# A change to a kernel

A Trainium2 kernel in Tile. Each change is traced through the code before it is run; then its result is given, and at the end why.

## The inputs

From the reference program:

~~~python
D_MODEL = 1024
BATCH = 1
SEQ = 1024
DEPTH = 2
N_HEADS = 8
N_KV_HEADS = 2
HEAD_DIM = 64
ATTN_WIDTH = N_HEADS * HEAD_DIM
KV_WIDTH = N_KV_HEADS * HEAD_DIM
WINDOW = 128
ROT_DIM = HEAD_DIM // 4
ROPE_THETA = 500000.0
HGRN_HEADS = 4
HGRN_HEAD_DIM = 128
HGRN_WIDTH = HGRN_HEADS * HGRN_HEAD_DIM
CHUNK = 64
NORM_EPS = 1e-6
MASK_VALUE = -1e30
SPLITS = (ATTN_WIDTH, KV_WIDTH, KV_WIDTH, ATTN_WIDTH,
          HGRN_WIDTH, HGRN_WIDTH, HGRN_WIDTH, HGRN_WIDTH,
          D_MODEL, D_MODEL)
IN_WIDTH = 2 * ATTN_WIDTH + 2 * KV_WIDTH + 4 * HGRN_WIDTH + 2 * D_MODEL
kernel_name = 'hybrid_swa_sink_hgrn2_gated_merge'
_drawn_inputs = setup_inputs
def setup_inputs(seed: int = 0) -> dict:
    key = jax.random.key(seed)
    ks = jax.random.split(key, 12)
    f32 = jnp.float32
    x = jax.random.normal(ks[0], (BATCH, SEQ, D_MODEL), f32)
    offsets = jax.random.randint(ks[1], (BATCH, 1), 0, 1024, dtype=jnp.int32)
    positions = (jnp.arange(SEQ, dtype=jnp.int32)[None, :] + offsets).astype(jnp.int32)
    norm_w = 1.0 + 0.02 * jax.random.normal(ks[2], (DEPTH, D_MODEL), f32)
    w_in = jax.random.normal(ks[3], (DEPTH, D_MODEL, IN_WIDTH), f32) * D_MODEL ** -0.5
    attn_sinks = 0.5 * jax.random.normal(ks[4], (DEPTH, N_HEADS), f32)
    hgrn_norm_w = 1.0 + 0.02 * jax.random.normal(ks[5], (DEPTH, HGRN_HEAD_DIM), f32)
    w_up_attn = jax.random.normal(ks[6], (DEPTH, ATTN_WIDTH, D_MODEL), f32) * ATTN_WIDTH ** -0.5
    w_up_hgrn = jax.random.normal(ks[7], (DEPTH, HGRN_WIDTH, D_MODEL), f32) * HGRN_WIDTH ** -0.5
    w_out = jax.random.normal(ks[8], (DEPTH, D_MODEL, D_MODEL), f32) * D_MODEL ** -0.5
    lb_logits = 0.1 * jax.random.normal(ks[9], (DEPTH, HGRN_WIDTH), f32)
    final_norm_w = 1.0 + 0.02 * jax.random.normal(ks[10], (D_MODEL,), f32)
    return {'x': x, 'positions': positions, 'norm_w': norm_w, 'w_in': w_in,
            'attn_sinks': attn_sinks, 'hgrn_norm_w': hgrn_norm_w, 'w_up_attn': w_up_attn,
            'w_up_hgrn': w_up_hgrn, 'w_out': w_out, 'lb_logits': lb_logits,
            'final_norm_w': final_norm_w}
def setup_inputs(seed=0):
    import zlib
    import numpy as np
    out = dict(_drawn_inputs(seed))
    spreads = {}
    factors = {'norm_w': 4.126,
     'attn_sinks': 27.08,
     'hgrn_norm_w': 6.191,
     'lb_logits': 8.0,
     'final_norm_w': 8.545}
    for name, (base, spread) in spreads.items():
        noise = np.random.default_rng([zlib.crc32(name.encode()), seed]).standard_normal(out[name].shape)
        drawn = base * np.exp(spread * noise) if base else spread * noise
        out[name] = __import__('jax').numpy.asarray(drawn.astype(out[name].dtype))
    for name, factor in factors.items():
        out[name] = (out[name] * factor).astype(out[name].dtype)
    return out
~~~

## The kernel

This version passes the check below.

~~~python
import math
from contextlib import ExitStack
import numpy as np
import concourse.bass as bass
import concourse.tile as tile
from concourse import mybir
from concourse._compat import with_exitstack
F32 = mybir.dt.float32
F32R = mybir.dt.float32r
I32 = mybir.dt.int32
AF = mybir.ActivationFunctionType
ALU = mybir.AluOpType
AX = mybir.AxisListType
P = 128
T = 1024
D = 1024
DEPTH = 2
NB = T // P
KT = D // P
NH = 8
HD = 64
NHG = 4
EPS = 1e-6
THETA = 500000.0
HALF = 8
IN_W = 5376
OQ, OKV, OZ, OQH, OF, OI, OG, OGA, OGH = 0, 512, 768, 1280, 1792, 2304, 2816, 3328, 4352
NLOW = 5
NSLOT = 36
@with_exitstack
def trunk_kernel(ctx, tc, x, positions, norm_w, w_in, attn_sinks, hgrn_norm_w, w_up_attn,
                 w_up_hgrn, w_out, lb_logits, final_norm_w, c_ident, c_band, c_diag, c_lev,
                 c_freq, out):
    nc = tc.nc
    V, S, G, PE = nc.vector, nc.scalar, nc.gpsimd, nc.tensor
    cp = ctx.enter_context(tc.tile_pool(name="cp", bufs=1))
    wp = ctx.enter_context(tc.tile_pool(name="wp", bufs=2))
    sp = ctx.enter_context(tc.tile_pool(name="sp", bufs=NSLOT))
    ap_ = ctx.enter_context(tc.tile_pool(name="ap", bufs=2))
    st = ctx.enter_context(tc.tile_pool(name="st", bufs=4))
    dp = ctx.enter_context(tc.tile_pool(name="dp", bufs=1, space=bass.MemoryType.DRAM))
    pj = ctx.enter_context(tc.tile_pool(name="pj", bufs=3, space=bass.MemoryType.PSUM))
    ps = ctx.enter_context(tc.tile_pool(name="ps", bufs=5, space=bass.MemoryType.PSUM))
    def slot(shape, name, dt=F32):
        return sp.tile(shape, dt, tag="slot", name=name)
    def bank(shape, name):
        return ps.tile(shape, F32, tag="bank", name=name)
    def bcast_row(row, nm, eng):
        t = slot([P, D], nm)
        eng.dma_start(t, row.rearrange("(o d) -> o d", o=1).broadcast_to([P, D]))
        return t
    xns = []
    wraws = {}
    for b in range(NB):
        xn = slot([P, D], f"x_{b}")
        nc.sync.dma_start(xn, x[0, b * P:(b + 1) * P])
        xns.append(xn)
        if b == 0:
            wb = bcast_row(norm_w[0], "nw_0", nc.sync)
            ident = cp.tile([P, P], F32, name="ident")
            nc.sync.dma_start(ident, c_ident)
        if b % 2:
            raw = wp.tile([P, KT, P], F32, tag="wraw", name=f"wr_z0_{b // 2}")
            c0 = OZ + (b // 2) * P
            nc.sync.dma_start(raw, w_in[0][:, c0:c0 + P].rearrange("(k p) c -> p k c", p=P))
            wraws[b // 2] = raw
    xd = dp.tile([T, D], F32, name="xd")
    def rsqrt(ssum, n, scale, nm):
        ms = st.tile([P, n], F32, tag=f"ms{n}", name=f"ms_{nm}")
        V.tensor_scalar(out=ms, in0=ssum, scalar1=scale, scalar2=EPS, op0=ALU.mult, op1=ALU.add)
        yi = st.tile([P, n], I32, tag=f"yi{n}", name=f"yi_{nm}")
        V.tensor_scalar(out=yi, in0=ms.bitcast(I32), scalar1=1, scalar2=None, op0=ALU.logical_shift_right)
        y = st.tile([P, n], F32, tag=f"y{n}", name=f"y_{nm}")
        V.tensor_scalar(out=y.bitcast(I32), in0=yi, scalar1=-1.0, scalar2=float(0x5F3759DF),
                        op0=ALU.mult, op1=ALU.add)
        t = st.tile([P, n], F32, tag=f"yt{n}", name=f"yt_{nm}")
        for _ in range(3):
            V.tensor_tensor(out=t, in0=y, in1=y, op=ALU.mult)
            V.scalar_tensor_tensor(out=t, in0=t, scalar=-0.5, in1=ms, op0=ALU.mult, op1=ALU.mult)
            V.scalar_tensor_tensor(out=y, in0=t, scalar=1.5, in1=y, op0=ALU.add, op1=ALU.mult)
        return y
    def split_w(raw, nm, k=KT):
        hi = wp.tile([P, k, P], F32R, tag="whi", name=f"whi_{nm}")
        lo = wp.tile([P, k, P], F32R, tag="wlo", name=f"wlo_{nm}")
        S.copy(hi, raw)
        V.tensor_tensor(out=lo, in0=raw, in1=hi.bitcast(F32), op=ALU.subtract)
        return hi, lo
    def chunk(w, c0, nm, k=KT):
        raw = wp.tile([P, k, P], F32, tag="wraw", name=f"wr_{nm}")
        nc.sync.dma_start(raw, w[:, c0:c0 + P].rearrange("(k p) c -> p k c", p=P))
        return split_w(raw, nm, k)
    def proj3(acc, terms):
        n = len(terms)
        for i, (lh, ll, rh, rl) in enumerate(terms):
            PE.matmul(acc, lhsT=ll, rhs=rh, start=i == 0, stop=False)
            PE.matmul(acc, lhsT=lh, rhs=rl, start=False, stop=False)
            PE.matmul(acc, lhsT=lh, rhs=rh, start=False, stop=i == n - 1)
    class HT:
        def __init__(self, nm):
            self.hi = [[slot([P, 2, 512], f"hh_{nm}_{a}_{j}", F32R) for j in range(KT // 2)] for a in range(2)]
            self.lo = [[slot([P, 2, 512], f"hl_{nm}_{a}_{j}", F32R) for j in range(KT // 2)] for a in range(2)]
        def half(self, a, k):
            return self.hi[a][k // 2][:, k % 2], self.lo[a][k // 2][:, k % 2]
        def block(self, b, k):
            a, o = b // 4, (b % 4) * P
            h, l = self.half(a, k)
            return h[:, o:o + P], l[:, o:o + P]
    def norm_scale(xn, wb, nm, dst, pool=True):
        ss = st.tile([P, 1], F32, tag="ss1", name=f"ss_{nm}")
        jk = ap_.tile([P, D], F32, tag="junk", name=f"jk_{nm}", bufs=1)
        S.activation(jk, xn, AF.Square, accum_out=ss)
        r = rsqrt(ss, 1, 1.0 / D, nm)
        if pool:
            G.tensor_tensor(out=dst, in0=xn, in1=wb, op=ALU.mult)
            V.tensor_scalar(out=dst, in0=dst, scalar1=r, scalar2=None, op0=ALU.mult)
        else:
            V.scalar_tensor_tensor(out=dst, in0=xn, scalar=r, in1=wb, op0=ALU.mult, op1=ALU.mult)
    def norm_block(xn, wb, hT, b, nm, pool=True):
        xs = slot([P, D], f"xs_{nm}")
        norm_scale(xn, wb, nm, xs, pool)
        a, o = b // 4, (b % 4) * P
        for g in range(2):
            tp = bank([P, 4, P], f"tp_{nm}_{g}")
            for j in range(4):
                k = 4 * g + j
                PE.transpose(tp[:, j], xs[:, k * P:(k + 1) * P], ident)
            for j in range(2):
                kp = 2 * g + j
                hi = hT.hi[a][kp][:, :, o:o + P]
                S.copy(hi, tp[:, 2 * j:2 * j + 2])
                V.tensor_tensor(out=hT.lo[a][kp][:, :, o:o + P], in0=tp[:, 2 * j:2 * j + 2],
                                in1=hi.bitcast(F32), op=ALU.subtract)
    def projA(w, c0, hT, nm, use, raw=None, first=False):
        wh, wl = chunk(w, c0, nm) if raw is None else split_w(raw, nm)
        for a, o, n in ([(0, 0, 256), (0, 256, 256), (1, 0, 512)] if first else [(0, 0, 512), (1, 0, 512)]):
            acc = pj.tile([P, n], F32, tag="pj", name=f"pj_{nm}_{a}_{o}")
            terms = []
            for k in range(KT):
                h, l = hT.half(a, k)
                terms.append((wh[:, k], wl[:, k], h[:, o:o + n], l[:, o:o + n]))
            proj3(acc, terms)
            use(a, slice(o, o + n), slice(a * 512 + o, a * 512 + o + n), acc)
    def split_rows(w, c0, n, nm):
        g = 1024 // n
        res = {}
        for k in range(0, KT, g):
            raw = wp.tile([P, g, n], F32, tag="wraw", name=f"wr_{nm}_{k}")
            nc.sync.dma_start(raw, w[k * P:(k + g) * P, c0:c0 + n].rearrange("(k p) c -> p k c", p=P))
            hi = slot([P, g, n], f"wh_{nm}_{k}", F32R)
            lo = slot([P, g, n], f"wl_{nm}_{k}", F32R)
            S.copy(hi, raw)
            V.tensor_tensor(out=lo, in0=raw, in1=hi.bitcast(F32), op=ALU.subtract)
            for j in range(g):
                res[k + j] = (hi[:, j], lo[:, j])
        return res
    hT = HT("0")
    for b in range(NB):
        norm_block(xns[b], wb, hT, b, f"n0_{b}", b % 2 == 1)
    band = cp.tile([P, 2 * P], F32, name="band")
    nc.sync.dma_start(band, c_band)
    mdiag = cp.tile([P, 32], F32, name="mdiag")
    nc.sync.dma_start(mdiag, c_diag)
    mlev = cp.tile([P, NLOW, 32], I32, name="mlev")
    nc.sync.dma_start(mlev, c_lev)
    freq = cp.tile([P, HALF], F32, name="freq")
    nc.sync.dma_start(freq, c_freq)
    posi = cp.tile([P, NB], I32, name="posi")
    nc.sync.dma_start(posi, positions.rearrange("o (b p) -> p (o b)", p=P))
    sink = cp.tile([P, DEPTH, NH], F32, name="sink")
    nc.sync.dma_start(sink, attn_sinks.rearrange("(o l) h -> o l h", o=1).broadcast_to([P, DEPTH, NH]))
    hnw = cp.tile([P, DEPTH], F32, name="hnw")
    nc.sync.dma_start(hnw, hgrn_norm_w.rearrange("l p -> p l"))
    lbl = cp.tile([P, DEPTH, NHG], F32, name="lbl")
    nc.sync.dma_start(lbl, lb_logits.rearrange("l (h p) -> p l h", p=P))
    lbm = cp.tile([P, NHG], F32, name="lbm")
    V.tensor_tensor(out=lbm, in0=lbl[:, 0], in1=lbl[:, 1], op=ALU.max)
    lbe = cp.tile([P, DEPTH, NHG], F32, name="lbe")
    for l in range(DEPTH):
        V.tensor_tensor(out=lbe[:, l], in0=lbl[:, l], in1=lbm, op=ALU.subtract)
    S.activation(lbe, lbe, AF.Exp)
    lbs = cp.tile([P, NHG], F32, name="lbs")
    V.tensor_tensor(out=lbs, in0=lbe[:, 0], in1=lbe[:, 1], op=ALU.add)
    V.reciprocal(lbs, lbs)
    lsm = cp.tile([P, DEPTH, NHG], F32, name="lsm")
    for l in range(DEPTH):
        V.tensor_tensor(out=lsm[:, l], in0=lbe[:, l], in1=lbs, op=ALU.mult)
    lb = cp.tile([P, DEPTH, NHG], F32, name="lb")
    V.tensor_tensor(out=lb[:, 0], in0=lsm[:, 0], in1=lsm[:, 0], op=ALU.subtract)
    lbc = cp.tile([P, NHG], F32, name="lbc")
    V.tensor_tensor(out=lbc, in0=lsm[:, 0], in1=lsm[:, 1], op=ALU.add)
    V.tensor_tensor(out=lb[:, 1], in0=lbc, in1=lsm[:, 0], op=ALU.subtract)
    oml = cp.tile([P, DEPTH, NHG], F32, name="oml")
    V.tensor_scalar(out=oml, in0=lb, scalar1=-1.0, scalar2=1.0, op0=ALU.mult, op1=ALU.add)
    posf = cp.tile([P, NB], F32, name="posf")
    V.tensor_copy(posf, posi)
    ang = cp.tile([P, NB, HALF], F32, name="ang")
    for b in range(NB):
        V.tensor_scalar(out=ang[:, b], in0=freq, scalar1=posf[:, b:b + 1], scalar2=None, op0=ALU.mult)
    nrn = cp.tile([P, NB, HALF], F32, name="nrn")
    big = 1.5 * 2.0 ** 23
    V.tensor_scalar(out=nrn, in0=ang, scalar1=1.0 / (2.0 * math.pi), scalar2=None, op0=ALU.mult)
    V.tensor_scalar(out=nrn, in0=nrn, scalar1=big, scalar2=None, op0=ALU.add)
    V.tensor_scalar(out=nrn, in0=nrn, scalar1=-big, scalar2=None, op0=ALU.add)
    rest = 2.0 * math.pi
    for bits in (2, 8, 8, 24):
        if bits == 24:
            c = float(np.float32(rest))
        else:
            e = math.floor(math.log2(rest))
            q = 2.0 ** (e - (7 if bits == 8 else 7))
            c = math.floor(rest / q) * q
        V.scalar_tensor_tensor(out=ang, in0=nrn, scalar=-c, in1=ang, op0=ALU.mult, op1=ALU.add)
        rest -= c
    V.tensor_scalar(out=ang, in0=ang, scalar1=3.1415925, scalar2=-3.1415925, op0=ALU.min, op1=ALU.max)
    cosd = cp.tile([P, NB, 2, HALF], F32, name="cosd")
    sind = cp.tile([P, NB, 2, HALF], F32, name="sind")
    S.activation(sind[:, :, 1], ang, AF.Sin)
    S.activation(nrn, ang, AF.Sin, scale=0.5)
    V.tensor_scalar(out=sind[:, :, 0], in0=sind[:, :, 1], scalar1=-1.0, scalar2=None, op0=ALU.mult)
    V.tensor_tensor(out=nrn, in0=nrn, in1=nrn, op=ALU.mult)
    for j in range(2):
        V.tensor_scalar(out=cosd[:, :, j], in0=nrn, scalar1=-2.0, scalar2=1.0, op0=ALU.mult, op1=ALU.add)
    scTs = []
    for j in range(2):
        t = cp.tile([P, NB, P], F32, name=f"scT{j}")
        G.memset(t, 0.0)
        scTs.append(t)
    for L in range(DEPTH):
        wi = w_in[L]
        zs = [[slot([P, 2, 512], f"z_{L}_{a}_{j}") for j in range(2)] for a in range(2)]
        for j in range(4):
            def use_z(a, o, t, acc, j=j):
                S.activation(zs[a][j // 2][:, j % 2, o], acc, AF.Silu)
            projA(wi, OZ + j * P, hT, f"z{L}_{j}", use_z, raw=wraws[j] if L == 0 else None, first=L == 0)
        wq = split_rows(wi, OQ, 512, f"q{L}")
        wkv = split_rows(wi, OKV, 256, f"kv{L}")
        prev = None
        for b in range(NB):
            nm = f"{L}_{b}"
            accq = pj.tile([P, 512], F32, tag="pj", name=f"pq_{nm}")
            acck = pj.tile([P, 256], F32, tag="pj", name=f"pk_{nm}")
            hb = [hT.block(b, k) for k in range(KT)]
            proj3(accq, [hb[k] + wq[k] for k in range(KT)])
            proj3(acck, [hb[k] + wkv[k] for k in range(KT)])
            qk = ap_.tile([P, 12, HD], F32, tag="qk", name=f"qk_{nm}")
            S.activation(qk[:, 0:8], accq.rearrange("p (h d) -> p h d", h=8), AF.Copy, scale=HD ** -0.5)
            for r in range(2):
                V.tensor_copy(qk[:, 8:12].rearrange("p (g r) d -> p g r d", g=2)[:, :, r],
                              acck[:, 0:128].rearrange("p (g d) -> p g d", g=2))
            vv = ap_.tile([P, 2, HD], F32, tag="vv", name=f"vv_{nm}", bufs=3)
            V.tensor_copy(vv, acck[:, 128:256].rearrange("p (g d) -> p g d", g=2))
            t1 = ap_.tile([P, 12, 16], F32, tag="t1", name=f"t1_{nm}")
            t2 = ap_.tile([P, 12, 16], F32, tag="t2", name=f"t2_{nm}")
            cb = cosd[:, b].rearrange("p j f -> p (j f)").unsqueeze(1).broadcast_to([P, 12, 16])
            G.tensor_tensor(out=t1, in0=qk[:, :, 0:16], in1=cb, op=ALU.mult)
            for j in range(2):
                sb = sind[:, b, j].unsqueeze(1).broadcast_to([P, 12, HALF])
                G.tensor_tensor(out=t2[:, :, j * 8:j * 8 + 8], in0=qk[:, :, 8 - j * 8:16 - j * 8], in1=sb,
                                op=ALU.mult)
            G.tensor_tensor(out=qk[:, :, 0:16], in0=t1, in1=t2, op=ALU.add)
            qT = ap_.tile([P, 4, P], F32, tag="qT", name=f"qT_{nm}")
            kT = ap_.tile([P, 2, P], F32, tag="kT", name=f"kT_{nm}", bufs=3)
            tp = bank([P, 4, P], f"tq_{nm}")
            for j in range(4):
                PE.transpose(tp[:, j], qk[:, 2 * j:2 * j + 2].rearrange("p h d -> p (h d)"), ident)
            S.copy(qT, tp)
            tp = bank([P, 2, P], f"tk_{nm}")
            for j in range(2):
                PE.transpose(tp[:, j], qk[:, 8 + 2 * j:10 + 2 * j].rearrange("p h d -> p (h d)"), ident)
            V.tensor_copy(kT, tp)
            parts = [0, 1] if b else [1]
            k0 = 0 if b else P
            mx = st.tile([P, NH], F32, tag="mx", name=f"mx_{nm}")
            ng = st.tile([P, NH], F32, tag="ng", name=f"ng_{nm}")
            sm = st.tile([P, NH], F32, tag="sm", name=f"sm_{nm}")
            es = st.tile([P, NH], F32, tag="es", name=f"es_{nm}")
            pts = []
            prs = [slot([P, 4, 2 * P], f"pr_{nm}_{g}") for g in range(2)]
            for g in range(2):
                scs = [bank([P, 2, 2 * P], f"sc_{nm}_{g}_{r}") for r in range(2)]
                for i in range(2):
                    for pt in parts:
                        for r in range(2):
                            rows = slice(r * HD, (r + 1) * HD)
                            PE.matmul(scs[r][:, i, pt * P:(pt + 1) * P], lhsT=qT[rows, 2 * g + i],
                                      rhs=(kT if pt else prev[0])[rows, g], start=True, stop=True)
                for i in range(2):
                    for r in range(2):
                        h = 4 * g + 2 * i + r
                        V.tensor_tensor_reduce(out=prs[g][:, h % 4, k0:], in0=scs[r][:, i, k0:], in1=band[:, k0:],
                                               scale=1.0, scalar=sink[:, L, h:h + 1], op0=ALU.add, op1=ALU.max,
                                               accum_out=mx[:, h:h + 1])
            V.tensor_scalar(out=ng, in0=mx, scalar1=-1.0, scalar2=None, op0=ALU.mult)
            V.tensor_tensor(out=es, in0=sink[:, L], in1=ng, op=ALU.add)
            S.activation(es, es, AF.Exp)
            for h in range(NH):
                pr = prs[h // 4][:, h % 4, k0:]
                S.activation(pr, pr, AF.Exp, bias=ng[:, h:h + 1], accum_out=sm[:, h:h + 1])
            V.tensor_tensor(out=sm, in0=sm, in1=es, op=ALU.add)
            V.reciprocal(sm, sm)
            for h in range(NH):
                pr = prs[h // 4][:, h % 4, k0:]
                V.tensor_scalar(out=pr, in0=pr, scalar1=sm[:, h:h + 1], scalar2=None, op0=ALU.mult)
            av = bank([P, 4, P], f"av_{nm}")
            for g in range(2):
                pT = slot([P, 2, 2, 2, P], f"pT_{nm}_{g}")
                for pt in parts:
                    tp = bank([P, 2, 2, P], f"tp_{nm}_{g}_{pt}")
                    for j in range(4):
                        PE.transpose(tp[:, j % 2, j // 2], prs[g][:, j, pt * P:(pt + 1) * P], ident)
                    if pt:
                        S.copy(pT[:, pt], tp)
                    else:
                        V.tensor_copy(pT[:, pt], tp)
                pts.append(pT)
            for g in range(2):
                for i, pt in enumerate(parts):
                    for r in range(2):
                        PE.matmul(av[r * HD:(r + 1) * HD, 2 * g:2 * g + 2].rearrange("p h q -> p (h q)"),
                                  lhsT=(vv if pt else prev[1])[:, g],
                                  rhs=pts[g][:, pt, r].rearrange("p h q -> p (h q)"),
                                  start=i == 0, stop=i == len(parts) - 1)
            o = (b % 4) * P
            for j in range(2):
                z = zs[b // 4][j][:, :, o:o + P]
                V.tensor_tensor(out=z, in0=av[:, 2 * j:2 * j + 2], in1=z, op=ALU.mult)
            prev = (kT, vv)
        bt = [[None] * 2 for _ in range(2)]
        for h in range(NHG):
            nm = f"{L}_{h}"
            f1 = slot([P, T], f"f1_{nm}")
            R = slot([P, T], f"R_{nm}")
            Q = slot([P, T], f"Q_{nm}")
            gs = slot([P, T], f"gs_{nm}")
            def use_f(a, o, t, acc):
                S.activation(f1[:, t], acc, AF.Sigmoid)
                S.activation(R[:, t], acc, AF.Sigmoid, scale=-1.0)
            def use_q(a, o, t, acc):
                S.activation(Q[:, t], acc, AF.Silu)
            def use_g(a, o, t, acc):
                S.activation(gs[:, t], acc, AF.Silu)
            projA(wi, OF + h * P, hT, f"f{nm}", use_f)
            projA(wi, OQH + h * P, hT, f"qh{nm}", use_q)
            if h == 0:
                wis = split_rows(wi, OI, 512, f"i{L}")
                it = [slot([P, NB, P], f"i_{L}_{j}") for j in range(NHG)]
                for b in range(NB):
                    acc = pj.tile([P, 512], F32, tag="pj", name=f"pi_{L}_{b}")
                    proj3(acc, [hT.block(b, k) + wis[k] for k in range(KT)])
                    for j in range(NHG):
                        if j % 2:
                            S.copy(it[j][:, b], acc[:, j * P:(j + 1) * P])
                        else:
                            V.tensor_copy(it[j][:, b], acc[:, j * P:(j + 1) * P])
            V.tensor_scalar(out=f1, in0=f1, scalar1=oml[:, L, h:h + 1], scalar2=lb[:, L, h:h + 1],
                            op0=ALU.mult, op1=ALU.add)
            V.tensor_scalar(out=R, in0=R, scalar1=oml[:, L, h:h + 1], scalar2=None, op0=ALU.mult)
            def low(lv):
                for c in range(NB):
                    for q in range(4):
                        o = c * P + q * 32
                        PE.matmul(lv[q * 32:(q + 1) * 32, c], lhsT=R[:, o:o + 32], rhs=Q[:, o:o + 32],
                                  start=True, stop=True)
            tab = slot([P, T], f"tab_{nm}")
            F = f1
            off = 0
            def grow(hh):
                nonlocal F, off
                n = T // (2 * hh)
                Fv = F[:, 0:2 * n].rearrange("p (n j) -> p n j", j=2)
                Qv = Q.rearrange("p (n j e) -> p n j e", j=2, e=hh)
                Rv = R.rearrange("p (n j e) -> p n j e", j=2, e=hh)
                V.tensor_tensor(out=Qv[:, :, 1], in0=Qv[:, :, 1], in1=Fv[:, :, 0:1].broadcast_to([P, n, hh]),
                                op=ALU.mult)
                V.tensor_tensor(out=Rv[:, :, 0], in0=Rv[:, :, 0], in1=Fv[:, :, 1:2].broadcast_to([P, n, hh]),
                                op=ALU.mult)
                Fn = tab[:, off:off + n]
                V.tensor_tensor(out=Fn, in0=Fv[:, :, 0], in1=Fv[:, :, 1], op=ALU.mult)
                off += n
                F = Fn
            acc = ap_.tile([P, NB, 32], F32, tag="acc", name=f"acc_{nm}")
            lvs = bank([P, 2, NB, 32], f"lv_{nm}_0")
            low(lvs[:, 0])
            V.tensor_tensor(out=Q, in0=Q, in1=f1, op=ALU.mult)
            V.tensor_tensor(out=acc, in0=lvs[:, 0], in1=mdiag.unsqueeze(1).broadcast_to([P, NB, 32]), op=ALU.mult)
            for lv in range(NLOW):
                j = (lv + 1) % 2
                if j == 0:
                    lvs = bank([P, 2, NB, 32], f"lv_{nm}_{lv + 1}")
                low(lvs[:, j])
                V.copy_predicated(acc, mlev[:, lv].unsqueeze(1).broadcast_to([P, NB, 32]), lvs[:, j])
                grow(1 << lv)
            scT = scTs[h % 2]
            for q in range(4):
                G.tensor_copy(scT[q * 32:(q + 1) * 32, :, q * 32:(q + 1) * 32], acc[q * 32:(q + 1) * 32])
            l32 = bank([P, NB, 32], f"l32_{nm}")
            for c in range(NB):
                for q in (0, 2):
                    o = c * P + q * 32
                    PE.matmul(l32[q * 32:(q + 1) * 32, c], lhsT=R[:, o:o + 32], rhs=Q[:, o + 32:o + 64],
                              start=True, stop=True)
            for q in (0, 2):
                S.copy(scT[q * 32:(q + 1) * 32, :, (q + 1) * 32:(q + 2) * 32], l32[q * 32:(q + 1) * 32])
            grow(32)
            l64 = bank([P, NB, 64], f"l64_{nm}")
            for c in range(NB):
                o = c * P
                PE.matmul(l64[0:64, c], lhsT=R[:, o:o + 64], rhs=Q[:, o + 64:o + 128], start=True, stop=True)
            S.copy(scT[0:64, :, 64:128], l64[0:64])
            grow(64)
            kn = slot([P, NB, P], f"kn_{nm}")
            for g in range(2):
                tp = bank([P, 4, P], f"tn_{nm}_{g}")
                for j in range(4):
                    PE.transpose(tp[:, j], R[:, (4 * g + j) * P:(4 * g + j + 1) * P], ident)
                S.copy(kn[:, 4 * g:4 * g + 4], tp)
            SS = slot([P, NB, P], f"S_{nm}")
            for g in range(2):
                kv = bank([P, 4, P], f"kv_{nm}_{g}")
                n = 4 if g == 0 else 3
                for j in range(n):
                    c = 4 * g + j
                    PE.matmul(kv[:, j], lhsT=kn[:, c], rhs=it[h][:, c], start=True, stop=True)
                for j in range(n):
                    c = 4 * g + j
                    if c == 0:
                        V.tensor_copy(SS[:, 1], kv[:, 0])
                    else:
                        V.scalar_tensor_tensor(out=SS[:, c + 1], in0=SS[:, c], scalar=F[:, c:c + 1],
                                               in1=kv[:, j], op0=ALU.mult, op1=ALU.add)
            ot = slot([P, NB, P], f"o_{nm}")
            so = st.tile([P, NB], F32, tag="so", name=f"so_{nm}")
            pos_ = []
            for g in range(2):
                po = bank([P, 4, P], f"po_{nm}_{g}")
                for j in range(4):
                    c = 4 * g + j
                    PE.matmul(po[:, j], lhsT=scT[:, c], rhs=it[h][:, c], start=True, stop=c == 0)
                    if c:
                        PE.matmul(po[:, j], lhsT=Q[:, c * P:(c + 1) * P], rhs=SS[:, c], start=False, stop=True)
                S.copy(ot[:, 4 * g:4 * g + 4], po)
                sq = ap_.tile([P, 4, P], F32, tag="junk", name=f"sq_{nm}_{g}", bufs=1)
                S.activation(sq, ot[:, 4 * g:4 * g + 4], AF.Square)
                V.tensor_reduce(out=so[:, 4 * g:4 * g + 4], in_=sq, axis=AX.X, op=ALU.add)
            ro = rsqrt(so, NB, 1.0 / P, f"o{nm}")
            V.tensor_tensor(out=ot, in0=ot, in1=ro.unsqueeze(2).broadcast_to([P, NB, P]), op=ALU.mult)
            projA(wi, OG + h * P, hT, f"g{nm}", use_g)
            for a in range(2):
                if h % 2 == 0:
                    bt[a][h // 2] = slot([P, 2, 512], f"b_{L}_{a}_{h // 2}")
                tp = bank([P, 4, P], f"tb_{nm}_{a}")
                for j in range(4):
                    PE.transpose(tp[:, j], ot[:, 4 * a + j], ident)
                V.scalar_tensor_tensor(out=bt[a][h // 2][:, h % 2], in0=tp.rearrange("p j q -> p (j q)"),
                                       scalar=hnw[:, L:L + 1], in1=gs[:, a * 512:(a + 1) * 512],
                                       op0=ALU.mult, op1=ALU.mult)
        def split_act(src, nm):
            res = []
            for a in range(2):
                row = []
                for j in range(2):
                    hi = slot([P, 2, 512], f"{nm}h_{a}_{j}", F32R)
                    lo = slot([P, 2, 512], f"{nm}l_{a}_{j}", F32R)
                    S.copy(hi, src[a][j])
                    V.tensor_tensor(out=lo, in0=src[a][j], in1=hi.bitcast(F32), op=ALU.subtract)
                    row.append((hi, lo))
                res.append(row)
            return res
        def up(a, m, wh, wl, src, dst, nm):
            acc = pj.tile([P, 512], F32, tag="pj", name=f"pu_{nm}")
            proj3(acc, [(wh[:, k], wl[:, k], src[a][k // 2][0][:, k % 2], src[a][k // 2][1][:, k % 2])
                        for k in range(4)])
            S.copy(dst, acc)
        asp = split_act(zs, f"a{L}")
        u1 = []
        for m in range(KT):
            u = slot([P, T], f"u1_{L}_{m}")
            wh, wl = chunk(w_up_attn[L], m * P, f"ua{L}_{m}", 4)
            for a in range(2):
                up(a, m, wh, wl, asp, u[:, a * 512:(a + 1) * 512], f"ua{L}_{m}_{a}")
            u1.append(u)
        bsp = split_act(bt, f"b{L}")
        u2 = [[slot([P, 2, 512], f"u2_{L}_{a}_{j}") for j in range(4)] for a in range(2)]
        for a in range(2):
            for m in range(KT):
                wh, wl = chunk(w_up_hgrn[L], m * P, f"uh{L}_{a}_{m}", 4)
                up(a, m, wh, wl, bsp, u2[a][m // 2][:, m % 2], f"uh{L}_{m}_{a}")
        mg = [[None] * KT for _ in range(2)]
        for m in range(KT):
            def use_a(a, o, t, acc, m=m):
                g = slot([P, 512], f"sa_{L}_{m}_{a}")
                S.activation(g, acc, AF.Sigmoid)
                uu = u1[m][:, a * 512:(a + 1) * 512]
                G.tensor_tensor(out=uu, in0=uu, in1=g, op=ALU.mult)
            def use_h(a, o, t, acc, m=m):
                g = slot([P, 512], f"sh_{L}_{m}_{a}")
                S.activation(g, acc, AF.Sigmoid)
                V.tensor_tensor(out=g, in0=g, in1=u2[a][m // 2][:, m % 2], op=ALU.mult)
                V.tensor_tensor(out=g, in0=g, in1=u1[m][:, a * 512:(a + 1) * 512], op=ALU.add)
                t = slot([P, 2, 512], f"mg_{L}_{m}_{a}", F32R)
                S.copy(t[:, 0], g)
                V.tensor_tensor(out=t[:, 1], in0=g, in1=t[:, 0].bitcast(F32), op=ALU.subtract)
                mg[a][m] = t
            projA(wi, OGA + m * P, hT, f"ga{L}_{m}", use_a)
            projA(wi, OGH + m * P, hT, f"gh{L}_{m}", use_h)
        last = L == DEPTH - 1
        def load_wo(n, nm):
            return split_rows(w_out[L], n * 512, 512, f"o{L}_{n}_{nm}")
        def out_part(b, n, wo, xn):
            acc = pj.tile([P, 512], F32, tag="pj", name=f"po_{L}_{b}_{n}")
            a, o = b // 4, (b % 4) * P
            proj3(acc, [(mg[a][k][:, 0, o:o + P], mg[a][k][:, 1, o:o + P]) + wo[k]
                        for k in range(KT)])
            V.tensor_tensor(out=xn[:, n * 512:(n + 1) * 512], in0=acc, in1=xn[:, n * 512:(n + 1) * 512], op=ALU.add)
        def load_x(b):
            xn = slot([P, D], f"xr_{L}_{b}")
            nc.sync.dma_start(xn, (x[0] if L == 0 else xd)[b * P:(b + 1) * P])
            return xn
        if last:
            wb = bcast_row(final_norm_w, "fnw", nc.sync)
            wo = [load_wo(n, "l") for n in range(2)]
            for b in range(NB):
                xn = load_x(b)
                for n in range(2):
                    out_part(b, n, wo[n], xn)
                y = slot([P, D], f"y_{b}")
                norm_scale(xn, wb, f"fin_{b}", y)
                nc.sync.dma_start(out[0, b * P:(b + 1) * P], y)
        else:
            wb = bcast_row(norm_w[L + 1], f"nw_{L + 1}", nc.sync)
            hTn = None
            order = [(0, 0), (0, 1), (1, 1), (1, 0)]
            wo = {}
            for a in range(2):
                xns = None
                for i in range(2):
                    aa, n = order[2 * a + i]
                    if (a, n) != (1, 1):
                        wo[n] = load_wo(n, f"{a}")
                    if xns is None:
                        xns = [load_x(4 * a + j) for j in range(4)]
                    for j in range(4):
                        b = 4 * a + j
                        out_part(b, n, wo[n], xns[j])
                        if i == 1:
                            nc.sync.dma_start(xd[b * P:(b + 1) * P], xns[j])
                            if hTn is None:
                                hTn = HT(f"{L + 1}")
                            norm_block(xns[j], wb, hTn, b, f"n{L + 1}_{b}")
            hT = hTn
def _constants():
    p = np.arange(P)
    q, k = p[:, None], np.arange(2 * P)[None, :] - P
    band = np.where((q - k >= 0) & (q - k < P), 0.0, -1e30).astype(np.float32)
    s, t = (p % 32)[:, None], np.arange(32)[None, :]
    diag = (s == t).astype(np.float32)
    lev = np.stack([(s // (2 * h) == t // (2 * h)) & (s % (2 * h) < h) & (t % (2 * h) >= h)
                    for h in (1, 2, 4, 8, 16)], axis=1).astype(np.int32)
    freq = np.power(np.float32(THETA), -np.arange(HALF, dtype=np.float32) * np.float32(2.0 / 16)).astype(np.float32)
    return {"c_ident": np.eye(P, dtype=np.float32), "c_band": band, "c_diag": diag, "c_lev": lev,
            "c_freq": np.ascontiguousarray(np.broadcast_to(freq, (P, HALF)))}
_INS = ["x", "positions", "norm_w", "w_in", "attn_sinks", "hgrn_norm_w", "w_up_attn", "w_up_hgrn",
        "w_out", "lb_logits", "final_norm_w"]
_OUTS = [((1, T, D), "float32")]
def kernel(**inputs):
    import concourse.bacc as _bacc
    from concourse.bass_utils import run_bass_kernel_spmd as _run
    nc = _bacc.Bacc("TRN2", target_bir_lowering=False, num_devices=1)
    given = {n: inputs[n] for n in _INS}
    given.update(_constants())
    arrays, args = {}, []
    for name, a in given.items():
        a = np.ascontiguousarray(a)
        arrays[f"in_{name}_dram"] = a
        args.append(nc.dram_tensor(f"in_{name}_dram", a.shape, mybir.dt.from_np(a.dtype), kind="ExternalInput").ap())
    for i, (shape, dtype) in enumerate(_OUTS):
        dt = mybir.dt.from_np(np.dtype(dtype))
        args.append(nc.dram_tensor(f"out_{i}_dram", shape, dt, kind="ExternalOutput").ap())
    with tile.TileContext(nc) as tc:
        trunk_kernel(tc, *args)
    r = _run(nc, [arrays], core_ids=[0])
    return r.results[0]["out_0_dram"]
~~~

## The check

Each version is built for the chip and then run in the instruction-level simulator with its race detector on. The run must end, and the outputs must be finite and agree with the reference within bounds. A version can fail by a data race, a semaphore race, a deadlock, NaN or inf, wrong values, a read of memory that it has not written, or a refusal by the build. The simulator fills memory that was never written with NaN and refuses most reads of bytes that still belong to an earlier tile. Tile gives a tile its slot at its first write; tiles of one tag take their slots in the order in which the code first writes them, while other ready work may be reordered; a deadlock over slots is found when the kernel is built.

## Change 1, to the kernel above

~~~diff
--- before.py
+++ after.py
@@ -45,9 +45,16 @@
         return sp.tile(shape, dt, tag="slot", name=name)
     def bank(shape, name):
         return ps.tile(shape, F32, tag="bank", name=name)
-    def bcast_row(row, nm, eng):
+    ones = cp.tile([1, P], F32, name="ones")
+    V.memset(ones, 1.0)
+    def bcast_row(row, nm):
+        r = ap_.tile([1, D], F32, tag="junk", name=f"r_{nm}", bufs=1)
+        nc.sync.dma_start(r, row.rearrange("(o d) -> o d", o=1))
         t = slot([P, D], nm)
-        eng.dma_start(t, row.rearrange("(o d) -> o d", o=1).broadcast_to([P, D]))
+        for j in range(2):
+            b = bank([P, 512], f"b_{nm}_{j}")
+            PE.matmul(b, lhsT=ones, rhs=r[:, j * 512:(j + 1) * 512], start=True, stop=True)
+            S.copy(t[:, j * 512:(j + 1) * 512], b)
         return t
     xns = []
     wraws = {}
@@ -56,7 +63,7 @@
         nc.sync.dma_start(xn, x[0, b * P:(b + 1) * P])
         xns.append(xn)
         if b == 0:
-            wb = bcast_row(norm_w[0], "nw_0", nc.sync)
+            wb = bcast_row(norm_w[0], "nw_0")
             ident = cp.tile([P, P], F32, name="ident")
             nc.sync.dma_start(ident, c_ident)
         if b % 2:
@@ -517,8 +524,7 @@
             nc.sync.dma_start(xn, (x[0] if L == 0 else xd)[b * P:(b + 1) * P])
             return xn
         if last:
-            wb = bcast_row(final_norm_w, "fnw", nc.sync)
-            wo = [load_wo(n, "l") for n in range(2)]
+            wb = bcast_row(final_norm_w, "fnw")
             for b in range(NB):
                 xn = load_x(b)
                 for n in range(2):
@@ -527,7 +533,7 @@
                 norm_scale(xn, wb, f"fin_{b}", y)
                 nc.sync.dma_start(out[0, b * P:(b + 1) * P], y)
         else:
-            wb = bcast_row(norm_w[L + 1], f"nw_{L + 1}", nc.sync)
+            wb = bcast_row(norm_w[L + 1], f"nw_{L + 1}")
             hTn = None
             order = [(0, 0), (0, 1), (1, 1), (1, 0)]
             wo = {}
~~~

### Trace

1. The hunks in order.
   - Hunk 1 adds `ones = cp.tile([1, P], F32, name="ones")`, filled by `V.memset(ones, 1.0)`. It rewrites `bcast_row`: a DMA puts the row into `r` `[1, D]` (tag `junk`, bufs=1), two matmuls go into `bank` tiles `[P, 512]`, and two `S.copy` calls fill `t`, a `slot` tile.
   - Hunk 2 drops the engine argument for `nw_0`.
   - Hunk 3, in the `if last:` branch, drops the engine argument for `fnw` and also removes `wo = [load_wo(n, "l") for n in range(2)]`.
   - Hunk 4 drops the engine argument in the `else` branch.

2. New space. The cost per partition is 512 bytes for `ones`; `r` is 4096 bytes, equal to the `junk` maximum already set by `jk` `[P, D]`.
   - Slots: 36 × 4096 = 147456. `wp`: 3 tags × 2 × 4096 = 24576.
   - `ap_`: 4096 + 6144 + 1536 + 1536 + 1536 + 4096 + 3072 + 2048 = 24064.
   - `st`: 14 tags × 4 × 32 = 1792.
   - `cp` with `ones`, small tiles padded to 32: 12992, of which 8192 is the two `scT` tiles.
   - The sum is 210880. The Trainium skill's SBUF page gives about 208 KiB usable, 212992 bytes. About 2 KiB remains, so space closes.

3. Operands of the new matmul. `lhsT=ones` is `[1, 128]` and `rhs=r[:, j*512:(j+1)*512]` is `[1, 512]`, both F32 on partition 0, so the contraction is K=1 and the output `[128, 512]` is 2 KiB, one bank. `start=True, stop=True` makes each a complete group. `ones` is written by `V.memset` before any call. The two copies cover columns 0..511 and 512..1023 of `t`, all 1024. Each output is 1.0 times one row element, which is the broadcast wanted. PSUM still has 3 + 5 = 8 banks.

4. Is there a cycle on `junk` with bufs=1? For `nw_0`, `r` is the first `junk` tile and is finished by two matmuls that need only the DMA and `ones`. `jk_n0_0` follows. At `nw_1` and `fnw` the `junk` tile before is a square of a finished head, read by an instruction already traced. No cycle arises here.

5. The removed load. Who now binds `wo` for `out_part(b, n, wo[n], xn)` in the last layer? `wo` is a local of `trunk_kernel`, and Python's `for L` loop makes no new scope. At L=0 the `else` branch ran `wo = {}` and filled keys 0 and 1. So at L=1 there is no NameError: `wo[0]` and `wo[1]` are layer 0's tiles, loaded from `w_out[0]`. The arithmetic at L=1 would use the wrong layer's weights. Whether the kernel reaches that depends on the slots.

6. Lifetimes. A tile's release depends on all of its accessors, so the L=1 reads extend the layer 0 tiles to the end of the kernel. One `load_wo` uses `split_rows` with n=512, so g = 1024 // 512 = 2, k takes 0, 2, 4, 6, and each trip writes `hi` and `lo`: 8 slots. The final contents of `wo` are `wo[1]` from a=0 and `wo[0]` reloaded at a=1, because `if (a, n) != (1, 1)` skips only the reload of key 1. That makes 16 slots held through all of layer 1, out of `NSLOT = 36`.

7. Layer 0's tail by hand, with `order = [(0, 0), (0, 1), (1, 1), (1, 0)]`.
   - a=0, i=0: `mg` holds 16 slots, `wb` 1, `wo[0]` 8 and the four `xns` 4: 29. The first `wo[0]` frees after its four parts, since the dict entry is later replaced.
   - a=0, i=1: `wo[1]` takes 8. The `out_part` calls for b=0..3 take no slot, so they can finish and free the 8 tiles of `mg[0]`. `norm_block` then first-writes `hi[0]` and `lo[0]` of `hTn`: 8 slots. The `xs` tiles and `xns` free afterwards.
   - a=1, i=0: four new `xns` are loaded; the (1,1) parts run with `wo[1]`. Before the change this was the last use of `wo[1]`, freeing 8. Now it is not.
   - a=1, i=1: `wo[0]` is reloaded. Held: `mg[1]` 8, `wb` 1, `wo[1]` 8, the a=0 half of `hTn` 8, `xns` 4, total 29. Seven remain and the reload wants 8, total 37.

8. Can anything free the 37th slot? The missing tile is the last `lo`, for k=6 and 7.
   - `mg[1][k]` frees only after the n=0 parts of b=4..7. Those need the missing `lo` to finish their groups, and pool `pj` has three accumulators, so b=7 cannot even start before one group finishes.
   - `xns` wait for the same parts through `V.tensor_tensor(out=xn...)`, then the store and `norm_block`.
   - `wb` waits for the `norm_block` of b=4..7.
   - The `hTn` half is read throughout layer 1, and `wo[1]` waits for the last layer's parts.
   Every holder waits on the missing slot. This is a cycle.

9. Would a slacker count there rescue it? In layer 1, `hT` takes 16, `wo` 16 and `zs` 4, exactly 36. `zs` frees only after `split_act`, `hT` after the gate projections. `wq = split_rows(wi, OQ, 512, ...)` then needs slots before attention can use `zs`. Nothing can free one, so the same shortage recurs independently of step 7's fine count.

10. Ranking. The broadcast through TensorE closes on operands, space and tags. The removed `load_wo` causes two faults: stale weights at L=1, which would give finite wrong values, and a slot cycle that extended lifetimes force. The cycle is met first, when the build places slots, and no reordering avoids it because `slot` tiles are first written in code order. The forecast is a deadlock over the `slot` tag, reported at build, before any value is computed.

Verdict before the run: it deadlocks (chance of passing: 2 in 100).

### Result

The version deadlocked.

~~~text
DeadlockException: Deadlock detected!
Tile wl_o0_0_1_6_6837 (needed by I-6839, InstTensorTensor from kernel.py::159) is waiting for a slot of tag 'slot' of pool 'sp' (bufs=36); all of that tag's slots are held by hh_1_0_0_6447, hh_1_0_1_6448, hh_1_0_2_6449, hh_1_0_3_6450, hl_1_0_0_6455, hl_1_0_1_6456, hl_1_0_2_6457, hl_1_0_3_6458, mg_0_0_1_5324, mg_0_1_1_5456, mg_0_2_1_5588, mg_0_3_1_5720, mg_0_4_1_5852, mg_0_5_1_5984, mg_0_6_1_6116, mg_0_7_1_6248, nw_1_6253, wh_o0_0_1_0_6818, wh_o0_0_1_2_6824, wh_o0_0_1_4_6830, wh_o0_0_1_6_6836, wh_o0_1_0_0_6398, wh_o0_1_0_2_6404, wh_o0_1_0_4_6410, wh_o0_1_0_6_6416, wl_o0_0_1_0_6819, wl_o0_0_1_2_ [cut]
Tile wr_z1_3_7286 (needed by I-7287, InstDMACopy from kernel.py::97) is waiting for a slot of tag 'wraw' of pool 'wp' (bufs=2); all of that tag's slots are held by wr_o0_0_1_6_6834, wr_z1_2_7228.
Tile whi_z1_2_7230 (needed by I-7232, InstTensorCopy from kernel.py::92) is waiting for a slot of tag 'whi' of pool 'wp' (bufs=2); all of that tag's slots are held by whi_z1_0_7114, whi_z1_1_7172.
Tile po_0_7_0_7041 (needed by I-7042, InstMatmult from kernel.py::102) is waiting for a slot of tag 'pj' of pool 'pj' (bufs=3); all of that tag's slots are held by po_0_4_0_6840, po_0_5_0_6907, po_0_6_0_6974.
If the tiles on a line above must be live at the same time, raise bufs= for their tag or give some of them another tag.
  line 585, in kernel: with tile.TileContext(nc) as tc:
~~~

## Trying a fix

Steps 5 to 8 found this fault. The missing tile wl_o0_0_1_6 is step 8's 37th slot; the printed holders wh_o0_1_0_0 to wh_o0_1_0_6 are the stale wo[1], kept live by layer 1's out_part. The list is cut. The last branch must load its own wo again.

~~~diff
--- before.py
+++ after.py
@@ -526,4 +526,5 @@
         if last:
             wb = bcast_row(final_norm_w, "fnw")
+            wo = [load_wo(n, "l") for n in range(2)]
             for b in range(NB):
                 xn = load_x(b)
~~~

Rebinding wo before layer 1's out_part ends the layer 0 tiles' lives inside layer 0, so wo[1] frees 8 slots before the reload, and layer 1 uses w_out[1]. In the last branch mg 16, wb 1 and wo 16 make 33, leaving three for xn, xs-free blocks and y, as in the passing kernel. The broadcast stays on TensorE; its space total of 210880 bytes, the shared junk tag and the K=1 float32 product are the remaining risks. Chance of passing: 88 in 100.

The patched version passed the check.

The run confirms that the build now places every slot and that layer 1's outputs agree with the reference; the patched version was not run on a chip. The patch cures the fault and adds no order beyond the first kernel's. It gives up only the deletion of the load and keeps the TensorE broadcast at all three calls. The pass shows that the pools fit, but does not measure the forecast's 210880 bytes.

## Why change 1 failed

One rule decides the case: a tile's release depends on all its accessors, including readers that a later trip of an unrolled Python loop adds. In the first kernel the deleted line rebound `wo` before the last layer's `out_part` calls, so no layer 0 weight tile had a reader beyond its own layer.

On a chip. The build stops while the instructions are being ordered, so no program exists and nothing reaches a chip.

The trace in hindsight. Step 6 decided it, and steps 7 and 8 carried the count to the very tile that the build named. Steps 2, 3 and 4 judged the broadcast sound, and the patched version, which keeps it, passed. Step 9's second shortage in layer 1 was not reached, since the build stopped earlier. Step 5's second fault, layer 0 weights used in layer 1, was not observed either; the patched version rules it out, because it restores the load in the last branch.

To carry over. When a change deletes the assignment of a name inside an unrolled Python layer loop, check whether an earlier trip's binding survives: later reads then take the old tiles, and their longer lifetimes must be recounted against the tag's bufs at each later first write of a tile of that tag.
